# A change to a kernel

A Trainium2 kernel in raw Bass. Each change is traced through the code before it is run; then its result is given, and at the end why.

## The inputs

From the reference program:

~~~python
D_MODEL = 1024
BATCH = 1
SEQ = 256
DEPTH = 2
CHUNK = 64
D_MIX = D_MODEL
HEAD_DIM = 64
LRU_WIDTH = D_MIX // 4
LRU_BLOCKS = 4
LRU_BLOCK_W = LRU_WIDTH // LRU_BLOCKS
LRU_CONV = 4
LRU_C = 8.0
SWA_HEADS = (D_MIX // 4) // HEAD_DIM
SWA_KV_HEADS = 2
SWA_GROUP = SWA_HEADS // SWA_KV_HEADS
SWA_WINDOW = 128
SWA_WIN_CHUNKS = SWA_WINDOW // CHUNK
DIFF_HEADS = (D_MIX // 2) // (2 * HEAD_DIM)
DIFF_VDIM = 2 * HEAD_DIM
Q_BLOCK = 128
REL_BUCKETS = 32
REL_MAX_DIST = 128
N_BIAS_HEADS = SWA_HEADS + DIFF_HEADS
D_FF = 2816
EPS = 1e-6
NEG_INF = -1e30
IN_SPLITS = (
    LRU_WIDTH,
    LRU_WIDTH,
    SWA_HEADS * HEAD_DIM,
    SWA_KV_HEADS * HEAD_DIM,
    SWA_KV_HEADS * HEAD_DIM,
    DIFF_HEADS * 2 * HEAD_DIM,
    DIFF_HEADS * 2 * HEAD_DIM,
    DIFF_HEADS * DIFF_VDIM,
)
D_IN = sum(IN_SPLITS)
IN_OFFSETS = tuple(int(v) for v in np.cumsum(IN_SPLITS)[:-1])
kernel_name = 'hybrid_parallel_heads_streaming_encoder'
~~~

The reference program's inputs, by name, type and shape:

~~~text
x: float32 [1, 256, 1024]
rel_bias: float32 [32, 8]
ffn1_norm_pre: float32 [2, 1024]
ffn1_norm_post: float32 [2, 1024]
ffn1_w_gate: float32 [2, 1024, 2816]
ffn1_w_up: float32 [2, 1024, 2816]
ffn1_w_down: float32 [2, 2816, 1024]
mix_norm_pre: float32 [2, 1024]
mix_norm_post: float32 [2, 1024]
w_in: float32 [2, 1024, 2560]
w_out: float32 [2, 1024, 1024]
lru_conv_w: float32 [2, 4, 256]
lru_conv_b: float32 [2, 256]
lru_w_a: float32 [2, 4, 64, 64]
lru_b_a: float32 [2, 256]
lru_w_x: float32 [2, 4, 64, 64]
lru_b_x: float32 [2, 256]
lru_lambda: float32 [2, 256]
swa_sinks: float32 [2, 4]
diff_lambda_q1: float32 [2, 64]
diff_lambda_k1: float32 [2, 64]
diff_lambda_q2: float32 [2, 64]
diff_lambda_k2: float32 [2, 64]
diff_head_gain: float32 [2, 4, 128]
ffn2_norm_pre: float32 [2, 1024]
ffn2_norm_post: float32 [2, 1024]
ffn2_w_gate: float32 [2, 1024, 2816]
ffn2_w_up: float32 [2, 1024, 2816]
ffn2_w_down: float32 [2, 2816, 1024]
~~~

## The kernel

This version passes the check below. Parts that the changes do not touch are left out, as marked.

~~~python
import math
from contextlib import ExitStack
import numpy as np
import concourse.bass as bass
from concourse import mybir
F32 = mybir.dt.float32
F32R = mybir.dt.float32r
I32 = mybir.dt.int32
ALU = mybir.AluOpType
ACT = mybir.ActivationFunctionType
AX = mybir.AxisListType.X
P = 128
L, S, D, FF = 2, 256, 1024, 2816
NT = S // P
KT = D // P
PAIRS = FF // (2 * P)
UC = 2 * P
HD = 64
# ... lines 19 to 22 left out
RING = 5
# ... lines 24 to 49 left out
PC_CONV = 0
# ... lines 51 to 54 left out
POST, PRE = 0, 1
def stage_unit(s, n):
    l, part = divmod(s, 3)
    return l * LAYER_UNITS + (0, FFN_UNITS, FFN_UNITS + MIX_UNITS)[part] + n
# ... lines 59 to 72 left out
def quarter(s, t, h):
    return 4 * s + 2 * t + h
def xs_number(s, t, h):
    return quarter(s - 1, t, h)
# ... lines 77 to 80 left out
class Chain:
    def __init__(self, eng, sem):
        self.eng, self.sem, self.n = eng, sem, 0
    def link(self, ins):
        self.n += 1
        ins.then_inc(self.sem, 1)
        self.eng.wait_ge(self.sem, self.n)
def program(nc, a, consts, out):
    ctx = ExitStack()
    with ctx:
        def sb(name, shape, dt=F32):
            return ctx.enter_context(nc.sbuf_tensor(name, shape, dt))
        def sem(name):
            return ctx.enter_context(nc.semaphore(name))
        ring_base = (nc.sbuf_base + 31) // 32 * 32
        raw = sb("raw", [P, RING, 2048])
        wlo = nc.alloc_sbuf_tensor_at("wlo", [P, RING, 2048], F32R, offset=ring_base)
        whi = sb("whi", [P, RING, 2048], F32R)
        xT = sb("xT", [P, KT, 2, S], F32R)
        yT = sb("yT", [P, KT, 2, S], F32R)
        x = sb("x", [P, NT, D])
        xs = sb("xs", [P, NT, D])
        junk = sb("junk", [P, D])
        turned_diff = sb("turned_diff", [P, 768])
        gains = sb("gains", [P, 2, D])
# ... lines 106 to 129 left out
        ident = sb("ident", [P, P])
        gain_cols = sb("gain_cols", [P, KT])
# ... lines 132 to 136 left out
        rs = sb("rs", [P, 2, 2])
# ... lines 138 to 141 left out
        UP = ctx.enter_context(nc.psum_tensor("UP", [P, 2048], F32))
        Y = ctx.enter_context(nc.psum_tensor("Y", [P, 2048], F32))
        shifts = nc.dram_tensor("shift_rows", [8, SHIFTS], F32, kind="Internal").ap()
        scratch = nc.dram_tensor("shift_scratch", [8, P, SHIFTS], F32, kind="Internal").ap()
        x_loaded = [[sem(f"x_loaded{t}{h}") for h in range(2)] for t in range(NT)]
        ones_set, gain_loaded, gain_turned, gain_ready = (sem(n) for n in ("ones_set", "gain_loaded", "gain_turned", "gain_ready"))
        scale_ready, scale_spread, gate_scaled, up_scaled = (sem(n) for n in ("scale_ready", "scale_spread", "gate_scaled", "up_scaled"))
        consts_loaded, ident_loaded = sem("consts_loaded"), sem("ident_loaded")
        vec_done, vec_copied, vec_stored, vec_spread, shifted_loaded = (
            sem(n) for n in ("vec_done", "vec_copied", "vec_stored", "vec_spread", "shifted_loaded"))
        bias_ready = sem("bias_ready")
        raw_loaded = [sem(f"raw_loaded{i}") for i in range(RING)]
        first_loaded, first_hi, first_lo = sem("first_loaded"), sem("first_hi"), sem("first_lo")
        hi_ready, lo_ready, unit_used = sem("hi_ready"), sem("lo_ready"), sem("unit_used")
        pre_loaded, post_loaded, params_loaded = sem("pre_loaded"), sem("post_loaded"), sem("params_loaded")
        y_banks, y_squared, y_weighed = sem("y_banks"), sem("y_squared"), sem("y_weighed")
# ... lines 158 to 163 stand in the diff
        gate_tanh, swished = sem("gate_tanh"), sem("swished")
        hid_ready, hid_hi, hid_lo = sem("hid_ready"), sem("hid_hi"), sem("hid_lo")
        first_tile, tile_copied, values_copied = (sem(n) for n in ("first_tile", "tile_copied", "values_copied"))
        keys_turned, keys_copied = sem("keys_turned"), sem("keys_copied")
        scores_done, logits_ready = sem("scores_done"), sem("logits_ready")
        exp_done, weights_ready = sem("exp_done"), sem("weights_ready")
        turned, turned_copied = sem("turned"), sem("turned_copied")
        att_done, att_squared, att_ready = sem("att_done"), sem("att_squared"), sem("att_ready")
        attT_done, mix_hi, mix_lo = sem("attT_done"), sem("mix_hi"), sem("mix_lo")
        sp_abs, sp_exp, sp_ready = sem("sp_abs"), sem("sp_exp"), sem("sp_ready")
        conv_ready, gates_done, gates_tanh = sem("conv_ready"), sem("gates_done"), sem("gates_tanh")
        decay_tanh, decay_sqrt = sem("decay_tanh"), sem("decay_sqrt")
        g_squared, g_cubed, g_tanh, lru_ready = sem("g_squared"), sem("g_cubed"), sem("g_tanh"), sem("lru_ready")
        dve_order, out_done = sem("dve_order"), sem("out_done")
        pad_zero, eps_set = sem("pad_zero"), sem("eps_set")
        block = ctx.enter_context(nc.Block())
        def cols(k, w):
            return w[:, k % RING, :].rearrange("p (k n) -> p k n", k=KT)
        def rows(k, w):
            return w[:, k % RING, :].rearrange("p (k n) -> p k n", k=2)
        def bank(ps, b, lo=0, hi=512):
            return ps[:, 512 * b + lo:512 * b + hi]
        def feature_half(h):
            return slice(HALF * h, HALF * h + HALF)
# ... lines 188 to 197 left out
        ones, gain_rows = att[:, 2, :], att[0:KT, 3, :]
        diagonal, scale_row = att[:, 0:2, :], lg[:, 0, :]
        half_scale, half_square = nw[:, 0, 0:NT], nw[:, 1, 0:NT]
        GAIN_TURNED, SCALE_ROW = bank(Y, 3, 0, KT), bank(Y, 1, 0, S)
        lru_conv = xs[:, 0, 0:512].rearrange("p (t s) -> p t s", t=2)
        lru_decay = xs[:, 0, 512:1024].rearrange("p (t s) -> p t s", t=2)
        lru_tanh = xs[:, 1, :].rearrange("p (g t s) -> p g t s", g=2, t=2)
# ... lines 205 to 209 left out
        SCORE_BANKS = (bank(Y, 0), bank(Y, 1), bank(Y, 2), bank(Y, 3))
        TURN_HI = (bank(UP, 2), bank(UP, 2), UP[:, 0:1024])
        TURN_LO = (bank(UP, 3), bank(UP, 3), bank(UP, 2))
        VALUES = (bank(UP, 2), bank(UP, 2), bank(UP, 0))
        OUT_TURNED = (bank(UP, 3), bank(UP, 3), bank(UP, 3))
        GATES = (bank(UP, 2), bank(UP, 3))
        KEYS = bank(Y, 0)
        @block.sync
        def _(sp):
            def row(t, l):
                return t[l:l + 1, :].rearrange("a n -> (a n)").partition_broadcast(P)
            def load(k, dst, src):
                if k >= RING:
                    sp.wait_ge(unit_used, k - RING + 1)
                sp.dma_start(dst, src).then_inc(raw_loaded[k % RING], 16)
            def load_cols(k, w, l, col):
                load(k, cols(k, raw), w[l].rearrange("(k p) n -> p k n", p=P)[:, :, col:col + UC])
            def load_rows(k, w, l, kt):
                load(k, rows(k, raw), w[l, kt * P:(kt + 2) * P, :].rearrange("(k p) n -> p k n", p=P))
            def load_pre(s):
                if s > 1:
                    sp.wait_ge(xs_ready, xs_number(s - 1, 1, 1) + 1)
                l, part = divmod(s, 3)
                sp.dma_start(gains[:, 0, :], row(a[("ffn1_norm_pre", "mix_norm_pre", "ffn2_norm_pre")[part]], l)).then_inc(pre_loaded, 16)
            def load_post(s):
                if s:
                    sp.wait_ge(y_weighed, 4 * s)
                l, part = divmod(s, 3)
                sp.dma_start(gains[:, 1, :], row(a[("ffn1_norm_post", "mix_norm_post", "ffn2_norm_post")[part]], l)).then_inc(post_loaded, 16)
            def ffn(s, first=0):
                l, part = divmod(s, 3)
                wg, wu, wd = (a[("ffn1_w_" if part == 0 else "ffn2_w_") + n] for n in ("gate", "up", "down"))
                for n, (kind, i) in enumerate(FFN_ORDER):
                    k = stage_unit(s, n)
# ... lines 244 to 278 left out
            for t in range(NT):
                for h in range(2):
                    sp.wait_ge(x_half, quarter(STAGES - 1, t, h) + 1)
# ... lines 282 to 284 left out
        def _(pool):
# ... lines 286 to 288 left out
            def small_parameters(l):
                if l:
                    pool.wait_ge(x_half, quarter(3 * l - 2, 1, 1) + 1)
# ... lines 292 to 324 left out
            for l in range(1, L):
                pool.wait_ge(hi_ready, stage_unit(3 * l - 1, 14))
                small_parameters(l)
        @block.tensor
        def _(pe):
# ... lines 330 to 332 left out
            def keep_clock(n):
                for _ in range(n):
                    nc.tensor.matmul(bank(Y, 1, 0, P), ones, ones, start=True, stop=True)
            def feature_unit(b, k):
                h, o = cols(k, whi), cols(k, wlo)
                pe.wait_ge(hi_ready, k + 1)
                for c in range(2):
                    for kt in range(KT):
                        nc.tensor.matmul(bank(UP, b + c), h[:, kt, c * P:c * P + P], xT[:, kt, :, :].rearrange("p h s -> p (h s)"),
                                         start=kt == 0, stop=False, skip_group_check=True)
                pe.wait_ge(lo_ready, k + 1)
                for c in range(2):
                    for kt in range(KT):
                        mm = nc.tensor.matmul(bank(UP, b + c, S, 2 * S), o[:, kt, c * P:c * P + P], xT[:, kt, 0, :],
                                              start=False, stop=kt == KT - 1, skip_group_check=True)
                mm.then_inc(unit_used, 1)
            def token_rows(k, parts, t, b, first, last):
                h, o = rows(k, whi), rows(k, wlo)
                for n, (act_hi, act_lo) in enumerate(parts):
                    for stat, mov, start, stop in ((act_hi, h, first and n == 0, False), (act_hi, o, False, False),
                                                   (act_lo, h, False, last and n == len(parts) - 1)):
                        mm = nc.tensor.matmul(bank(Y, 2 * t + b), stat[:, t * P:(t + 1) * P],
                                              mov[:, n, 512 * b:512 * b + 512], start=start, stop=stop)
                return mm
            def both_banks(k, parts, t, first=False, steps=range(6)):
                h, o = rows(k, whi), rows(k, wlo)
                for step in steps:
# ... lines 360 to 362 left out
                    for b in range(2):
                        mm = nc.tensor.matmul(bank(Y, 2 * t + b), stat[:, t * P:(t + 1) * P],
                                              mov[:, n, 512 * b:512 * b + 512], start=first and step == 0, stop=False)
                return mm
            def turn(s, t, h):
                src = xs if s else x
                if s:
                    pe.wait_ge(xs_ready, xs_number(s, t, h) + 1)
                else:
                    pe.wait_ge(x_loaded[t][h], 16)
                for kt in range(4 * h, 4 * h + 4):
# ... lines 374 to 380 stand in the diff
                def both(w, kt):
                    return w[:, k % RING:k % RING + 2, UC * kt:UC * kt + UC]
                if t == 0:
                    pe.wait_ge(hi_ready, k + 2)
# ... lines 385 to 398 stand in the diff
                dst, tok = bank(Y, 2 * t, 0, UC), slice(t * P, t * P + P)
                w, level = ((whi, 0), (wlo, 0), (whi, 1))[product]
                if product == 0:
                    pe.wait_ge(hi_ready if half else first_hi, 1)
                    pe.wait_ge(xT_hi, quarter(0, t, half) + 1)
                elif product == 1:
                    pe.wait_ge(lo_ready if half else first_lo, 1)
                else:
                    pe.wait_ge(xT_lo, quarter(0, t, half) + 1)
                first, last = half == product == 0, half == 1 and product == (2 if t else 1)
                for kt in range(4 * half, 4 * half + 4):
                    mm = nc.tensor.matmul(dst, xT[:, kt, level, tok], cols(0, w)[:, kt, :], start=first and kt == 0, stop=last and kt == KT - 1)
                if last:
                    mm.then_inc(unit_used if t else tok_first, 1)
            def second_unit(t):
                dst, tok = bank(Y, 2 * t, UC, 2 * UC), slice(t * P, t * P + P)
                h, o = cols(1, whi), cols(1, wlo)
                pe.wait_ge(hi_ready, 2)
                for part in range(2):
                    for kt in range(KT):
                        nc.tensor.matmul(dst, xT[:, kt, part, tok], h[:, kt, :], start=kt == part == 0, stop=False)
                pe.wait_ge(lo_ready, 2)
                for kt in range(KT):
                    mm = nc.tensor.matmul(dst, xT[:, kt, 0, tok], o[:, kt, :], start=False, stop=kt == KT - 1)
                mm.then_inc(unit_used if t else tok_first, 1)
            def enter_first():
# ... lines 425 to 428 left out
                nc.tensor.transpose(GAIN_TURNED, gain_rows, ident[0:KT, 0:KT]).then_inc(gain_turned, 1)
                turn(0, 0, 0)
                turn(0, 0, 1)
# ... lines 432 to 434 left out
                turn(0, 1, 0)
                turn(0, 1, 1)
# ... lines 437 to 445 left out
                first_unit(1, 1, 2)
                pe.wait_ge(consts_loaded, 32)
                nc.tensor.matmul(UP[0:8, 0:SHIFTS], table[:, :], onehot[:, :], start=True, stop=True).then_inc(vec_done, 1)
                second_unit(0)
                second_unit(1)
                for t in range(NT):
                    pe.wait_ge(scale_ready, t + 1)
                    mm = nc.tensor.matmul(SCALE_ROW[:, t * P:t * P + P], ones, diagonal[:, t, :], start=True, stop=True)
# ... lines 454 to 462 stand in the diff
                def hidden_parts(i):
                    return [(hidden(i)[:, n, 0, :], hidden(i)[:, n, 1, :]) for n in range(2)]
                def hidden_ready(i):
                    pe.wait_ge(hid_lo, hid_number(s, i) + 1)
                def gate_unit(i):
                    k = ffn_unit(s, "gate", i)
                    if i > 1:
                        pe.wait_ge(gate_sum, pair_number(s, i - 1) + 1)
# ... lines 471 to 476 left out
                def turn_first_pair():
                    for t in range(NT):
                        pe.wait_ge(tok_hid, 2 * f + t + 1)
                        for c in range(2):
                            tr = nc.tensor.transpose(bank(Y, 0, S * c + P * t, S * c + P * t + P),
                                                     hid[:, t, c * P:(c + 1) * P], ident[:, :])
                    tr.then_inc(tok_turned, 1)
                pe.wait_ge(xT_lo, quarter(s, 1, 1) + 1)
# ... lines 485 to 507 left out
                for i in TAIL:
# ... lines 509 to 511 left out
                    else:
                        token_rows(k, hidden_parts(i), 1, 0, False, True).then_inc(y_banks, 1)
                        if s + 1 < STAGES:
                            turn(s + 1, 0, 0)
                        token_rows(k, hidden_parts(i), 1, 1, False, True).then_inc(unit_used, 1)
            def scores(l, j):
# ... lines 518 to 525 left out
                def operands(r, part):
# ... lines 527 to 530 left out
                for n in range(4):
                    r, part = n // 2, n % 2
                    q, k = operands(r, part)
                    half = slice(HD * part, HD * part + HD)
                    nc.tensor.matmul(SCORE_BANKS[part][:, S * r:S * r + S], q[half, P:S], k[half, :], start=True, stop=True)
                for n in range(4):
                    r, part = n // 2, n % 2
                    q, k = operands(r, part)
                    half = slice(HD * part, HD * part + HD)
                    mm = nc.tensor.matmul(SCORE_BANKS[2 + part][:, P * r:P * r + P], q[half, 0:P], k[half, 0:P],
                                          start=True, stop=True)
                mm.then_inc(scores_done, 1)
            def turn_keys(l):
                wait_tile_copied(pe, l, U_SWKV, 1)
                pe.wait_ge(logits_ready, 2 * (l * JOBS + JOB_B) + 2)
                for t in range(NT):
                    for h in range(2):
                        tr = nc.tensor.transpose(KEYS[:, S * h + P * t:S * h + P * t + P], kdup[:, t, P * h:P * h + P], ident[:, :])
                tr.then_inc(keys_turned, 1)
            def turn_weights(l, j):
# ... lines 551 to 556 left out
                for m in range(n):
                    tr = nc.tensor.transpose(TURN_LO[j][:, P * m:P * m + P], maps_lo(prob)[:, 4 - n + m, :], ident[:, :])
                tr.then_inc(turned, 1)
# ... lines 560 to 577 left out
            def turn_output(l, j):
                pe.wait_ge(att_ready, l * JOBS + j + 1)
                for t in range(NT):
                    for f in range(2):
                        tr = nc.tensor.transpose(OUT_TURNED[j][:, (2 * f + t) * P:(2 * f + t) * P + P], att[:, 2 * t + f, :],
                                                 ident[:, :])
                tr.then_inc(attT_done, 1)
# ... lines 585 to 591 left out
            def mixer(s):
# ... lines 593 to 618 left out
                pe.wait_ge(xT_lo, quarter(s, 1, 1) + 1)
# ... lines 620 to 669 left out
                turn(s + 1, 0, 0)
# ... lines 671 to 680 left out
        def _(act):
            A = nc.scalar
            def split(k):
                if k >= ALL_UNITS:
                    return
                act.wait_ge(raw_loaded[k % RING], (k // RING + 1) * 16)
                if k >= RING:
                    act.wait_ge(unit_used, k - RING + 1)
                A.activation(whi[:, k % RING, :], raw[:, k % RING, :], ACT.Copy).then_inc(hi_ready, 1)
            def split_first(h):
                act.wait_ge(raw_loaded[0] if h else first_loaded, 16)
                part = slice(1024 * h, 1024 * h + 1024)
                A.activation(whi[:, 0, part], raw[:, 0, part], ACT.Copy).then_inc(hi_ready if h else first_hi, 1)
            def square_y(s, t, b):
                wait_y_bank(act, s - 1, 2 * t + b)
                A.activation(junk[:, feature_half(b)], bank(Y, 2 * t + b), ACT.Square,
                             accum_out=ss[:, t, POST, b:b + 1]).then_inc(y_squared, 1)
            def square_x(s, t, h):
                if s:
                    act.wait_ge(x_half, quarter(s - 1, t, h) + 1)
                else:
                    act.wait_ge(x_loaded[t][h], 16)
                A.activation(junk[:, feature_half(h)], x[:, t, feature_half(h)], ACT.Square,
                             accum_out=ss[:, t, PRE, h:h + 1]).then_inc(x_squared, 1)
            def norm_root(s, t, kind):
                factor = 1.0 if kind == PRE or (s - 1) % 3 == 1 else 0.5
                if kind == POST:
                    act.wait_ge(y_squared, quarter(s - 1, t, 1) + 1)
                else:
                    act.wait_ge(x_squared, quarter(s, t, 1) + 1)
                act.wait_ge(root_base, root_number(s, t, kind) + 1)
                A.activation(root[:, t, kind:kind + 1], ss[:, t, kind, 1:2], ACT.Sqrt, scale=1.0 / (D * factor * factor),
                             bias=base_sum[:, t, kind:kind + 1]).then_inc(root_ready, 1)
            def turned_hi(s, t, h):
                act.wait_ge(xs_turned, quarter(s, t, h) + 1)
                if s == 0:
                    act.wait_ge(gain_ready, 1)
                    for kt in range(4 * h, 4 * h + 4):
                        ins = A.activation(xT[:, kt, 0, t * P:t * P + P], UP[:, 1024 * t + P * kt:1024 * t + P * kt + P], ACT.Copy,
                                           scale=gain_cols[:, kt:kt + 1])
                    ins.then_inc(xT_hi, 1)
# ... lines 722 to 727 stand in the diff
            def enter_first():
                square_x(0, 0, 0)
                turned_hi(0, 0, 0)
                turned_hi(0, 0, 1)
                split_first(0)
                square_x(0, 0, 1)
                norm_root(0, 0, PRE)
                turned_hi(0, 1, 0)
                split_first(1)
                turned_hi(0, 1, 1)
# ... lines 738 to 740 left out
                norm_root(0, 1, PRE)
            def enter(s):
                for t in range(NT):
                    square_y(s, t, 0)
                    if t:
                        turned_hi(s, 0, 0)
                    square_y(s, t, 1)
                    norm_root(s, t, POST)
                    if t:
                        turned_hi(s, 0, 1)
# ... lines 751 to 758 stand in the diff
                    act.wait_ge(hid_ready, pair_number(s, i) + 1)
                    if i >= 4:
                        act.wait_ge(unit_used, ffn_unit(s, "down", i - 4) + 1)
                    A.activation(hidden(i)[:, :, 0, :], hid[:, :, :], ACT.Copy).then_inc(hid_hi, 1)
                def token_tanh(t):
                    if t == 0:
                        act.wait_ge(tok_first, 2 * f + 2)
                    else:
# ... lines 767 to 769 left out
                    A.activation(tanh[:, t, :], bank(Y, 2 * t, 0, UC), ACT.Tanh, scale=half_scale[:, t:t + 1] if s == 0 else 0.5).then_inc(tok_tanh, 1)
                def first_hidden_hi():
                    act.wait_ge(tok_turned, f + 1)
                    A.activation(hidden(0)[:, :, 0, :], bank(Y, 0).rearrange("p (c s) -> p c s", c=2), ACT.Copy).then_inc(hid_hi, 1)
                def gate_parts(i, lead):
                    act.wait_ge(unit_used, ffn_unit(s, "gate", i) + 1)
                    A.activation(gate_small[:, :, :], UP[:, 0:1024].rearrange("p (f c) -> p f c", f=2)[:, :, S:2 * S],
                                 ACT.Copy).then_inc(gate_low, 1)
# ... lines 778 to 781 left out
                    A.activation(tanh[:, :, :], gate[:, :, :], ACT.Tanh, scale=0.5).then_inc(gate_tanh, 1)
                def up_parts(i):
                    act.wait_ge(unit_used, ffn_unit(s, "up", i) + 1)
                    A.activation(up_small[:, :, :], UP[:, 1024:2048].rearrange("p (f c) -> p f c", f=2)[:, :, S:2 * S],
                                 ACT.Copy).then_inc(up_low, 1)
                split(stage_unit(s, 2))
                token_tanh(0)
                split(stage_unit(s, 3))
                token_tanh(1)
                split(stage_unit(s, 4))
                split(stage_unit(s, 5))
# ... lines 793 to 805 left out
            def mixer(s):
                l = s // 3
                def values_copy(t):
                    if t == 0:
                        act.wait_ge(first_tile, l * IN_UNITS + 2)
                    else:
                        act.wait_ge(unit_used, stage_unit(s, 1) + 1)
                    A.activation(dv[:, t, :], bank(Y, 2 * t), ACT.Copy).then_inc(values_copied, 1)
                def tile(u, t):
                    if t:
                        act.wait_ge(unit_used, stage_unit(s, u) + 1)
                    else:
                        act.wait_ge(first_tile, l * IN_UNITS + u + 1)
                    src = bank(UP, t, 0, S)
                    if u == U_SWKV:
                        keys = src[:, 0:P].rearrange("p (h d) -> p h d", h=2).unsqueeze(2).to_broadcast([P, 2, 2, HD])
                        A.activation(kdup[:, t, :].rearrange("p (h c d) -> p h c d", h=2, c=2), keys, ACT.Copy)
                        ins = A.activation(swv[:, t, :], src[:, P:2 * P], ACT.Copy)
                    else:
# ... lines 825 to 827 left out
                        ins = A.activation(dst, src, ACT.Copy)
                    ins.then_inc(tile_copied, 1)
                def keys_copy():
                    act.wait_ge(keys_turned, l + 1)
                    A.activation(swk[:, :, :], KEYS.rearrange("p (h s) -> p h s", h=2), ACT.Copy).then_inc(keys_copied, 1)
                def exps(j, between):
                    act.wait_ge(logits_ready, 2 * (l * JOBS + j) + 1)
                    for m in range(4):
                        A.activation(maps_hi(prob)[:, m, :], maps_hi(logit)[:, m, :], ACT.Exp, scale=-1.0,
                                     bias=sm[:, 2, m:m + 1], accum_out=sm[:, 3, m:m + 1])
                    between()
                    act.wait_ge(logits_ready, 2 * (l * JOBS + j) + 2)
                    for m in range(4):
                        e = A.activation(maps_lo(prob)[:, m, :], maps_lo(logit)[:, m, :], ACT.Exp, scale=-1.0,
                                         bias=sm[:, 2, 4 + m:5 + m], accum_out=sm[:, 3, 4 + m:5 + m])
                    if j == JOB_SWA:
                        e = A.activation(sm[:, 12, :], sm[:, 5, :], ACT.Exp)
                    e.then_inc(exp_done, 1)
                def copy_turned(j):
# ... lines 847 to 851 left out
                    A.activation(probT[:, lo_at:lo_at + n * P], TURN_LO[j][:, 0:n * P], ACT.Copy).then_inc(turned_copied, 1)
                def square_output(j):
                    act.wait_ge(att_done, l * JOBS + j + 1)
                    A.activation(junk[:, 0:512], VALUES[j], ACT.Square).then_inc(att_squared, 1)
                def output_hi(j):
                    act.wait_ge(attT_done, l * JOBS + j + 1)
                    kt = JOB_KT[j]
                    A.activation(yT[:, kt:kt + 2, 0, :], OUT_TURNED[j].rearrange("p (f s) -> p f s", f=2), ACT.Copy).then_inc(mix_hi, 1)
# ... lines 860 to 875 left out
                def decay_root():
                    act.wait_ge(decay_tanh, l + 1)
                    A.activation(lru_sqrt[:, :, :], lru_decay[:, :, :], ACT.Sqrt, scale=-1.0).then_inc(decay_sqrt, 1)
                def sp(n):
                    split(stage_unit(s, n))
# ... lines 881 to 921 left out
                A.activation(lru_gsq[:, :, :], lg[:, :, :], ACT.Square, scale=math.sqrt(0.044715)).then_inc(g_squared, 1)
# ... lines 923 to 925 left out
                A.activation(lru_gtanh[:, :, :], lru_gsq[:, :, :], ACT.Tanh, scale=GELU_C).then_inc(g_tanh, 1)
                copy_turned(JOB_SWA)
                act.wait_ge(lru_ready, l + 1)
                A.activation(yT[:, 0:2, 0, :], lru_out[:, :, :], ACT.Copy).then_inc(mix_hi, 1)
# ... lines 930 to 933 left out
            def small_parameters(l):
                act.wait_ge(sp_abs, l + 1)
                A.activation(sm[:, 8, 0:2], sm[:, 7, 0:2], ACT.Exp, scale=-1.0)
                A.activation(sm[:, 0, 4:6], sm[:, 0, 0:2], ACT.Exp).then_inc(sp_exp, 1)
            act.dma_start(gain_rows, a["ffn1_norm_pre"][0:1, :].rearrange("a (k p) -> (a k) p", p=P)).then_inc(gain_loaded, 16)
            act.dma_start(ident[:, :], consts["ident"][:, :]).then_inc(ident_loaded, 16)
# ... lines 940 to 952 left out
        @block.vector
        def _(dve):
            chain = Chain(dve, dve_order)
            link = chain.link
            V = nc.vector
            def split(k):
                if k >= ALL_UNITS:
                    return
# ... lines 961 to 973 stand in the diff
                part = slice(1024 * h, 1024 * h + 1024)
                V.tensor_tensor(wlo[:, 0, part], raw[:, 0, part], whi[:, 0, part].bitcast(F32), ALU.subtract).then_inc(lo_ready if h else first_lo, 1)
            def rsqrt4(y, sums, scale, eps):
                v, half, w, t = (nw[:, i, 0:4] for i in range(4))
                def times_squared(factor):
                    link(V.tensor_tensor(w, y, y, ALU.mult))
                    link(V.tensor_tensor(w, w, factor, ALU.mult))
                link(V.scalar_tensor_tensor(v, sums, scale, eps, ALU.mult, ALU.add))
                V.tensor_scalar(half, v, -0.5, None, ALU.mult)
# ... lines 983 to 987 left out
                times_squared(half)
                link(V.scalar_tensor_tensor(y, w, 1.5, y, ALU.add, ALU.mult))
            def norm_base(s, t, kind):
                factor = 1.0 if kind == PRE or (s - 1) % 3 == 1 else 0.5
                scale, eps = 1.0 / (D * factor * factor), EPS / (factor * factor)
                if kind == POST:
                    dve.wait_ge(y_squared, quarter(s - 1, t, 0) + 1)
                else:
                    dve.wait_ge(x_squared, quarter(s, t, 0) + 1)
                V.tensor_scalar(base_sum[:, t, kind:kind + 1], ss[:, t, kind, 0:1], scale, eps, ALU.mult, ALU.add).then_inc(root_base, 1)
                link(V.tensor_scalar(half_sum[:, t, kind, 0:1], ss[:, t, kind, 0:1], -0.5 * scale, -0.5 * eps, ALU.mult, ALU.add))
            def norm_scale(s, t, kind):
                factor = 1.0 if kind == PRE or (s - 1) % 3 == 1 else 0.5
                y, w, half = rs[:, t, kind:kind + 1], rw[:, t, kind:kind + 1], half_sum[:, t, kind, 1:2]
                if kind == POST:
                    dve.wait_ge(y_squared, quarter(s - 1, t, 1) + 1)
                else:
                    dve.wait_ge(x_squared, quarter(s, t, 1) + 1)
                V.scalar_tensor_tensor(half, ss[:, t, kind, 1:2], -0.5 / (D * factor * factor), half_sum[:, t, kind, 0:1], ALU.mult, ALU.add)
                dve.wait_ge(root_ready, root_number(s, t, kind) + 1)
                link(V.reciprocal(y, root[:, t, kind:kind + 1]))
                link(V.scalar_tensor_tensor(w, y, half, y, ALU.mult, ALU.mult))
                link(V.scalar_tensor_tensor(y, w, 1.5, y, ALU.add, ALU.mult))
            def weigh_y(s, t, b):
                dve.wait_ge(post_loaded, 16 * s)
                dve.wait_ge(y_squared, quarter(s - 1, t, b) + 1)
                V.tensor_tensor(xs[:, t, feature_half(b)], bank(Y, 2 * t + b), gains[:, 1, feature_half(b)], ALU.mult).then_inc(y_weighed, 1)
            def add_y(s, t, h):
                dve.wait_ge(y_weighed, quarter(s - 1, t, h) + 1)
                part = x[:, t, feature_half(h)]
                V.scalar_tensor_tensor(part, xs[:, t, feature_half(h)], rs[:, t, POST:POST + 1], part, ALU.mult, ALU.add).then_inc(x_half, 1)
            def weigh_x(s, t, h):
                dve.wait_ge(pre_loaded, 16 * s)
# ... lines 1021 to 1026 stand in the diff
                if s == 0:
                    for kt in range(4 * h, 4 * h + 4):
                        ins = V.scalar_tensor_tensor(xT[:, kt, 1, tok], UP[:, 1024 * t + P * kt:1024 * t + P * kt + P], gain_cols[:, kt:kt + 1],
                                                     xT[:, kt, 0, tok].bitcast(F32), ALU.mult, ALU.subtract)
                    ins.then_inc(xT_lo, 1)
                    return
                V.tensor_tensor(xT[:, 4 * h:4 * h + 4, 1, tok], bank(UP, 2 * t + h).rearrange("p (k s) -> p k s", k=4),
                                xT[:, 4 * h:4 * h + 4, 0, tok].bitcast(F32), ALU.subtract).then_inc(xT_lo, 1)
            def post(s, t, between=lambda: None):
                weigh_y(s, t, 0)
                norm_base(s, t, POST)
                between()
                weigh_y(s, t, 1)
# ... lines 1040 to 1050 stand in the diff
                V.tensor_scalar(half_scale[:, t:t + 1], scale, 0.5, None, ALU.mult)
                V.scalar_tensor_tensor(half_square[:, t:t + 1], scale, 0.5, scale, ALU.mult, ALU.mult)
                V.tensor_scalar(diagonal[:, t, :], ident[:, :], scale, None, ALU.mult).then_inc(scale_ready, 1)
            def enter_first():
                dve.wait_ge(gain_turned, 1)
                V.tensor_copy(gain_cols[:, :], GAIN_TURNED).then_inc(gain_ready, 1)
                norm_base(0, 0, PRE)
                dve.wait_ge(gain_ready, 1)
                turned_lo(0, 0, 0)
                turned_lo(0, 0, 1)
                split_first(0)
                first_scale(0)
                turned_lo(0, 1, 0)
                split_first(1)
                turned_lo(0, 1, 1)
                split(1)
                norm_base(0, 1, PRE)
                dve.wait_ge(vec_done, 1)
# ... lines 1069 to 1081 stand in the diff
                f = ffn_number(s)
                def token_hidden(t):
                    dve.wait_ge(tok_tanh, 2 * f + t + 1)
                    half = half_square[:, t:t + 1] if s == 0 else 0.5
                    link(V.scalar_tensor_tensor(gate[:, t, :], tanh[:, t, :], 1.0, bank(Y, 2 * t, 0, UC), ALU.add, ALU.mult))
                    V.scalar_tensor_tensor(hid[:, t, :], gate[:, t, :], half, bank(Y, 2 * t, UC, 2 * UC), ALU.mult, ALU.mult).then_inc(tok_hid, 1)
                def first_hidden_lo():
                    dve.wait_ge(hid_hi, hid_number(s, 0) + 1)
                    V.tensor_tensor(hidden(0)[:, :, 1, :], bank(Y, 0).rearrange("p (c s) -> p c s", c=2),
                                    hidden(0)[:, :, 0, :].bitcast(F32), ALU.subtract).then_inc(hid_lo, 1)
                def hidden_lo(i):
                    dve.wait_ge(hid_hi, hid_number(s, i) + 1)
                    V.tensor_tensor(hidden(i)[:, :, 1, :], hid[:, :, :], hidden(i)[:, :, 0, :].bitcast(F32), ALU.subtract).then_inc(hid_lo, 1)
# ... lines 1095 to 1097 left out
                def gate_parts(i, lead):
# ... lines 1099 to 1103 left out
                    V.tensor_tensor(gate[:, :, :], UP[:, 0:1024].rearrange("p (f c) -> p f c", f=2)[:, :, 0:S],
# ... lines 1105 to 1110 left out
                def up_parts(i):
                    dve.wait_ge(up_low, pair_number(s, i) + 1)
                    V.tensor_tensor(up[:, :, :], UP[:, 1024:2048].rearrange("p (f c) -> p f c", f=2)[:, :, 0:S],
# ... lines 1114 to 1121 left out
                split(stage_unit(s, 2))
                token_hidden(0)
                split(stage_unit(s, 3))
# ... lines 1125 to 1128 left out
                split(stage_unit(s, 4))
                split(stage_unit(s, 5))
# ... lines 1131 to 1176 left out
            def mixer(s):
# ... lines 1178 to 1180 left out
                def softmax_logits(j):
# ... lines 1182 to 1184 left out
                    for level, (maps, keys) in enumerate(((maps_hi, S), (maps_lo, P))):
                        for m in range(4):
                            part, r = divmod(m, 2)
                            head, n = {JOB_A: 4 + r, JOB_B: 6 + r, JOB_SWA: part + 2 * r}[j], 4 * level + m
                            ins = V.tensor_tensor_reduce(maps(logit)[:, m, :], SCORE_BANKS[2 * level + part][:, keys * r:keys * r + keys],
                                                         bias[:, head, S - keys:S], -SCALE, sinks[:, 1, n:n + 1] if j == JOB_SWA else 3.0e38,
                                                         ALU.add, ALU.min, sm[:, 2, n:n + 1])
                        if level and j == JOB_SWA:
                            link(ins)
                            ins = V.tensor_tensor(sm[:, 5, :], sm[:, 2, :], sinks[:, 0, :], ALU.add)
                        ins.then_inc(logits_ready, 1)
                def softmax_weights(j):
# ... lines 1197 to 1202 left out
                    first, second = (sm[:, i, :].rearrange("q (h p r) -> q h p r", h=2, p=2)[:, :, p, :] for i, p in ((3, 0), (4, 1)))
                    link(V.scalar_tensor_tensor(second, first, sm[:, 1, 0:1], second, ALU.mult, ALU.mult))
                    for maps, at in ((maps_hi, 0), (maps_lo, 4)):
                        for h in range(2):
                            ins = V.scalar_tensor_tensor(maps(prob)[:, 2 + h], maps(prob)[:, 2 + h], sm[:, 4, at + 2 + h:at + 3 + h],
                                                         maps(prob)[:, h], ALU.mult, ALU.add)
                    ins.then_inc(weights_ready, 1)
# ... lines 1210 to 1213 left out
                def job_output(j):
                    src = VALUES[j]
                    if j == JOB_SWA:
                        dve.wait_ge(att_done, l * JOBS + j + 1)
                        dve.wait_ge(weights_ready, l * JOBS + j + 1)
                        for t, r in ((0, sm[:, 4, 4:8]), (1, sm[:, 4, 0:4])):
                            ins = V.tensor_tensor(att[:, 2 * t:2 * t + 2, :].rearrange("p r (h d) -> p r h d", d=HD),
# ... lines 1221 to 1223 left out
                        ins.then_inc(att_ready, 1)
# ... lines 1225 to 1229 left out
                    for i in range(4):
                        head = i % 2 + (2 if j == JOB_B else 0)
                        ins = V.scalar_tensor_tensor(att[:, i, :], src[:, P * i:P * i + P], sm[:, 10, i:i + 1],
                                                     hgain[:, P * head:P * head + P], ALU.mult, ALU.mult)
                    ins.then_inc(att_ready, 1)
                def output_lo(n, kt, src):
                    dve.wait_ge(mix_hi, l * OUT_UNITS + n)
                    V.tensor_tensor(yT[:, kt:kt + 2, 1, :], src, yT[:, kt:kt + 2, 0, :].bitcast(F32), ALU.subtract).then_inc(mix_lo, 1)
                def job_lo(j, n):
                    output_lo(n, JOB_KT[j], OUT_TURNED[j].rearrange("p (f s) -> p f s", f=2))
                def conv():
                    wait_tile_copied(dve, l, U_LRU_X, 1)
                    for t in range(2):
                        ins = V.tensor_scalar(lru_conv[:, t, :], lx[:, t, 0:S], par[:, PC_CONV + 4 * t:PC_CONV + 4 * t + 1],
                                              par[:, PC_CB + t:PC_CB + t + 1], ALU.mult, ALU.add)
                    link(ins)
                    for tap in range(1, 4):
                        for t in range(2):
                            c = PC_CONV + 4 * t + tap
                            ins = V.scalar_tensor_tensor(lru_conv[:, t, :], lx[:, t, tap:tap + S], par[:, c:c + 1], lru_conv[:, t, :],
                                                         ALU.mult, ALU.add)
                        if tap < 3:
                            link(ins)
                    ins.then_inc(conv_ready, 1)
# ... lines 1254 to 1258 left out
                def recurrence():
                    dve.wait_ge(decay_sqrt, l + 1)
                    link(V.tensor_tensor(lru_conv[:, :, :], lru_conv[:, :, :], lru_sqrt[:, :, :], ALU.mult))
                    for t in range(2):
                        ins = V.tensor_tensor_scan(lru_out[:, t, :], lru_a[:, t, :], lru_conv[:, t, :], 0.0, ALU.mult, ALU.add)
                    link(ins)
# ... lines 1265 to 1289 left out
                sp(11)
                softmax_logits(JOB_SWA)
                sp(12)
                job_output(JOB_B)
                softmax_weights(JOB_SWA)
                gelu_cube()
                job_lo(JOB_B, 2)
                gelu_gate()
# ... lines 1298 to 1306 stand in the diff
            V.memset(lruw[:, :, :, :], 0.0).then_inc(pad_zero, 1)
            enter_first()
            for s in range(STAGES):
                if s:
                    enter(s)
                if s % 3 == 1:
                    mixer(s)
                else:
                    ffn(s)
            for t in range(NT):
                post(STAGES, t)
def shape_constants():
# ... lines 1319 to 1324 left out
    return {
        "onehot": (np.arange(32)[:, None] == bucket[None, :]).astype(np.float32),
        "ident": np.eye(P, dtype=np.float32),
# ... lines 1328 to 1349 left out
~~~

## The check

Each version is built for the chip and then run in the instruction-level simulator with its race detector on. The run must end, and the outputs must be finite and agree with the reference within bounds. A version can fail by a data race, a semaphore race, a deadlock, NaN or inf, wrong values, a read of memory that it has not written, or a refusal by the build. The simulator fills memory that was never written with NaN and refuses most reads of bytes that still belong to an earlier tile.

## Change 1, to the kernel above

~~~diff
--- before.py
+++ after.py
@@ -158,6 +158,7 @@
         x_half, x_squared = sem("x_half"), sem("x_squared")
         root_base, root_ready = sem("root_base"), sem("root_ready")
         xs_ready, xs_turned, xT_hi, xT_lo = sem("xs_ready"), sem("xs_turned"), sem("xT_hi"), sem("xT_lo")
+        xs_piece, piece_turned, piece_hi = sem("xs_piece"), sem("piece_turned"), sem("piece_hi")
         tok_first, tok_tanh, tok_hid, tok_turned = (sem(n) for n in ("tok_first", "tok_tanh", "tok_hid", "tok_turned"))
         gate_low, up_low = sem("gate_low"), sem("up_low")
         gate_sum, up_sum = sem("gate_sum"), sem("up_sum")
@@ -374,7 +375,15 @@
                     tr = nc.tensor.transpose(UP[:, 1024 * t + P * kt:1024 * t + P * kt + P],
                                              src[:, t, kt * P:(kt + 1) * P], ident[:, :])
                 tr.then_inc(xs_turned, 1)
-            def token_pair(s, t, first_signal):
+            def turn_piece(s, c):
+                if c:
+                    pe.wait_ge(xs_ready, xs_number(s, 1, 0) + 1)
+                else:
+                    pe.wait_ge(xs_piece, s)
+                for kt in range(2 * c, 2 * c + 2):
+                    tr = nc.tensor.transpose(UP[:, 1024 + P * kt:1024 + P * kt + P], xs[:, 1, kt * P:(kt + 1) * P], ident[:, :])
+                tr.then_inc(xs_turned if c else piece_turned, 1)
+            def token_pair(s, t, first_signal, between=lambda n: None):
                 k = stage_unit(s, 0)
                 assert k % RING + 1 < RING
                 tok, dst = slice(t * P, t * P + P), bank(Y, 2 * t).rearrange("p (u n) -> p u n", u=2)
@@ -385,14 +394,22 @@
                     pe.wait_ge(lo_ready, k + 2)
                 for half in range(2):
                     part = range(4 * half, 4 * half + 4)
-                    pe.wait_ge(xT_hi, quarter(s, t, half) + 1)
+                    if t == 0 or half:
+                        pe.wait_ge(xT_hi, quarter(s, t, half) + 1)
                     for kt in part:
+                        if t and kt == 0:
+                            pe.wait_ge(piece_hi, s)
+                        if t and kt == 2:
+                            pe.wait_ge(xT_hi, quarter(s, 1, 0) + 1)
                         nc.tensor.matmul(dst, xT[:, kt, 0, tok], both(whi, kt), start=kt == 0, stop=False)
+                    if t and half == 0:
+                        turn(s, 1, 1)
                     for kt in part:
                         nc.tensor.matmul(dst, xT[:, kt, 0, tok], both(wlo, kt), start=False, stop=False)
                 for kt in range(KT):
                     if kt % 4 == 0:
                         pe.wait_ge(xT_lo, quarter(s, t, kt // 4) + 1)
+                    between(kt)
                     mm = nc.tensor.matmul(dst, xT[:, kt, 1, tok], both(whi, kt), start=False, stop=kt == KT - 1)
                 mm.then_inc(unit_used if t else first_signal, 2)
             def first_unit(t, half, product):
@@ -454,9 +471,10 @@
                 mm.then_inc(scale_spread, 1)
             def enter(s, first_signal):
                 turn(s, 0, 1)
-                token_pair(s, 0, first_signal)
-                for h in range(2):
-                    turn(s, 1, h)
+                def pieces(kt):
+                    if kt >= KT - 2:
+                        turn_piece(s, kt - (KT - 2))
+                token_pair(s, 0, first_signal, pieces)
                 token_pair(s, 1, first_signal)
             def ffn(s):
                 f = ffn_number(s)
@@ -722,6 +740,13 @@
                     return
                 A.activation(xT[:, 4 * h:4 * h + 4, 0, t * P:t * P + P],
                              bank(UP, 2 * t + h).rearrange("p (k s) -> p k s", k=4), ACT.Copy).then_inc(xT_hi, 1)
+            def piece_high(s, c):
+                if c:
+                    act.wait_ge(xs_turned, quarter(s, 1, 0) + 1)
+                else:
+                    act.wait_ge(piece_turned, s)
+                A.activation(xT[:, 2 * c:2 * c + 2, 0, P:2 * P], bank(UP, 2, 256 * c, 256 * c + 256).rearrange("p (k s) -> p k s", k=2),
+                             ACT.Copy).then_inc(xT_hi if c else piece_hi, 1)
             def load_root_table():
                 act.wait_ge(eps_set, 1)
                 A.activation(nw[:, 3, 3:4], epsb[:, :], ACT.Sqrt)
@@ -751,8 +776,9 @@
                     for h in range(2):
                         square_x(s, t, h)
                     norm_root(s, t, PRE)
-                for h in range(2):
-                    turned_hi(s, 1, h)
+                for c in range(2):
+                    piece_high(s, c)
+                turned_hi(s, 1, 1)
             def ffn(s):
                 f = ffn_number(s)
                 def hidden_hi(i):
@@ -961,13 +987,12 @@
                 dve.wait_ge(hi_ready, k + 1)
                 V.tensor_tensor(wlo[:, k % RING, :], raw[:, k % RING, :], whi[:, k % RING, :].bitcast(F32),
                                 ALU.subtract).then_inc(lo_ready, 1)
-            def split_half(k, h):
+            def split_part(k, lo, hi):
                 if k >= ALL_UNITS:
                     return
                 dve.wait_ge(hi_ready, k + 1)
-                part = slice(1024 * h, 1024 * h + 1024)
-                ins = V.tensor_tensor(wlo[:, k % RING, part], raw[:, k % RING, part], whi[:, k % RING, part].bitcast(F32), ALU.subtract)
-                if h:
+                ins = V.tensor_tensor(wlo[:, k % RING, lo:hi], raw[:, k % RING, lo:hi], whi[:, k % RING, lo:hi].bitcast(F32), ALU.subtract)
+                if hi == 2048:
                     ins.then_inc(lo_ready, 1)
             def split_first(h):
                 dve.wait_ge(hi_ready if h else first_hi, 1)
@@ -1021,6 +1046,11 @@
                 dve.wait_ge(x_half, quarter(s - 1, t, h) + 1)
                 V.scalar_tensor_tensor(xs[:, t, feature_half(h)], x[:, t, feature_half(h)], rs[:, t, PRE:PRE + 1],
                                        gains[:, 0, feature_half(h)], ALU.mult, ALU.mult).then_inc(xs_ready, 1)
+            def weigh_piece(s, c):
+                dve.wait_ge(x_half, quarter(s - 1, 1, 0) + 1)
+                part = slice(256 * c, 256 * c + 256)
+                V.scalar_tensor_tensor(xs[:, 1, part], x[:, 1, part], rs[:, 1, PRE:PRE + 1], gains[:, 0, part],
+                                       ALU.mult, ALU.mult).then_inc(xs_ready if c else xs_piece, 1)
             def turned_lo(s, t, h):
                 dve.wait_ge(xT_hi, quarter(s, t, h) + 1)
                 tok = slice(t * P, t * P + P)
@@ -1040,11 +1070,6 @@
                 norm_scale(s, t, POST)
                 for h in range(2):
                     add_y(s, t, h)
-            def pre(s, t):
-                norm_base(s, t, PRE)
-                norm_scale(s, t, PRE)
-                for h in range(2):
-                    weigh_x(s, t, h)
             def first_scale(t):
                 scale = rs[:, t, PRE:PRE + 1]
                 norm_scale(0, t, PRE)
@@ -1069,13 +1094,22 @@
                 V.tensor_scalar(vec[:, :], UP[0:8, 0:SHIFTS], 1.0 / SCALE, None, ALU.mult).then_inc(vec_copied, 1)
                 first_scale(1)
             def enter(s):
-                split_half(stage_unit(s, 1), 0)
+                second = stage_unit(s, 1)
+                split_part(second, 0, 1024)
                 post(s, 0)
-                pre(s, 0)
-                split_half(stage_unit(s, 1), 1)
+                norm_base(s, 0, PRE)
+                split_part(second, 1024, 1536)
+                norm_scale(s, 0, PRE)
+                for h in range(2):
+                    weigh_x(s, 0, h)
+                split_part(second, 1536, 2048)
                 post(s, 1, lambda: turned_lo(s, 0, 0))
                 turned_lo(s, 0, 1)
-                pre(s, 1)
+                norm_base(s, 1, PRE)
+                norm_scale(s, 1, PRE)
+                for c in range(2):
+                    weigh_piece(s, c)
+                weigh_x(s, 1, 1)
                 turned_lo(s, 1, 0)
                 turned_lo(s, 1, 1)
             def ffn(s):
@@ -1298,9 +1332,9 @@
                 output_lo(3, 0, lru_out[:, :, :])
                 sp(13)
                 job_output(JOB_SWA)
-                split_half(stage_unit(s, 14), 0)
+                split_part(stage_unit(s, 14), 0, 1024)
                 job_lo(JOB_SWA, 4)
-                split_half(stage_unit(s, 14), 1)
+                split_part(stage_unit(s, 14), 1024, 2048)
             V.memset(ones, 1.0).then_inc(ones_set, 1)
             V.memset(epsb[:, :], EPS).then_inc(eps_set, 1)
             V.memset(lx[:, :, 0:3], 0.0)
~~~

### Trace

Step 1. The diff, hunk by hunk.
- 158: adds semaphores xs_piece, piece_turned, piece_hi.
- 374: adds PE `turn_piece(s, c)`, two transposes each into UP columns 1024 + P*kt, from xs[:,1]; `token_pair` gains `between`.
- 385: for t = 1, waits on piece_hi and xT_hi move inside the kt loop, and `turn(s, 1, 1)` enters half 0; `between(kt)` enters the low loop.
- 454: `enter` on PE puts the two pieces before kt = 6 and kt = 7 of the low loop of pair 0, and drops the two turns between the pairs.
- 722, 751: ACT `piece_high` copies UP bank 2 in two halves of 256 columns into xT; it replaces turned_hi(s,1,0).
- 961, 1298: `split_half` becomes `split_part(k, lo, hi)` on wlo, lo_ready.
- 1021, 1040, 1069: DVE `weigh_piece` writes xs[:,1,0:256] and [256:512]; `pre` is removed and inlined.

Step 2. split_part. In `enter` the ranges are 0:1024, 1024:1536 and 1536:2048, which cover the slot; only hi == 2048 increments lo_ready, so the count stays one per unit. The mixer's calls are 0:1024 and 1024:2048. Each part waits `hi_ready, k + 1`. No uncovered columns.

Step 3. Counts of the new semaphores. DVE runs `enter(s)` for s = 1, 2, up to the last stage, and each run has one weigh_piece(s,0), so xs_piece reaches s in stage s: 1 at s = 1, 4 at s = 4, 5 at s = 5. PE waits `xs_piece, s`, ACT waits `piece_turned, s`, PE waits `piece_hi, s`. Each has one incrementing engine.
xs_ready still gets four per stage: weigh_x(s,0,0), weigh_x(s,0,1), weigh_piece(s,1), weigh_x(s,1,1). For s = 1, xs_number(1,1,0)+1 = quarter(0,1,0)+1 = 3, the third of these. xs_turned gets turn(0,0), turn(0,1), turn_piece(1), turn(1,1), so quarter(1,1,0)+1 = 7 is piece 1 after the four of stage 0. xT_hi counts likewise. The numbers agree.

Step 4. Is there a cycle? PE stands at kt = 6 of pair 0 until weigh_piece(s,0). Before it, DVE needs turned_lo(s,0,1), which needs xT_hi of quarter (0,1); ACT gives that after norm_root(s,1,POST), from the turn(s,0,1) that PE has already issued. DVE's norm_scale(s,1,PRE) needs root_ready, and ACT reaches that through square_x and x_half, with nothing from pair 0's last matmuls. The lo_ready that PE needs at t = 0 comes from split_part(1536:2048), before post(s,1). In pair 1, turn(s,1,1) needs weigh_x(s,1,1), which DVE issues before any turned_lo of t = 1. No ring closes.

Step 5. Operands and data. weigh_piece reads gains[:,0]; weigh_x(s,0,·), earlier on the same queue, holds `dve.wait_ge(pre_loaded, 16 * s)`. It reads x[:,1,0:512] after `x_half` of (1,0), and that add_y is also the last reader of the old xs columns. norm_scale links its final rs write. The piece columns add up: c = 0 gives kt 0, 1, UP 1024 to 1279; c = 1 gives kt 2, 3, UP 1280 to 1535. piece_high reads bank(UP, 2, 256*c, 256*c+256), the same columns, into xT kt 2c to 2c+1. ACT may read PSUM, and PE writes it. Values would be right.

Step 6. Does pair 1 overwrite Y bank 2 too early? Its first matmul follows piece_hi, hence piece_turned, hence xs_piece, which DVE issues after weigh_y(s,1,0) has read Y bank 2; add_y waits `y_weighed`. ACT's square_y of that bank was waited for through y_squared. Ordered.

Step 7. turn(s,1,1) in the middle of pair 1 writes UP 1024 + P*4 to 2047, which is bank 3. ACT's piece_high(1) and DVE's turned_lo(s,1,0) work on bank 2. Different banks, so no conflict there. The open accumulation is in Y bank 2 and is not touched by a transpose into UP.

Step 8. The two pieces share UP bank 2 on all 128 partitions. What separates ACT's read of piece 0 from PE's write of piece 1?
PE, stage 1: wait xs_piece >= 1; transposes kt 0, 1 into 1024:1280, the last doing piece_turned -> 1; the kt = 6 matmul into Y bank 0; `pe.wait_ge(xs_ready, xs_number(s, 1, 0) + 1)`, i.e. 3; transposes kt 2, 3 into 1280:1536.
ACT: `act.wait_ge(piece_turned, s)`, i.e. 1; activation reading 1024:1280, then piece_hi -> 1.
xs_ready = 3 comes from DVE's weigh_piece(1,1), which waits only on x_half and follows weigh_piece(1,0) on the DVE queue. DVE waits for nothing of piece_high(0). PE's wait on piece_hi first occurs in token_pair(s,1), after turn_piece(s,1).

Step 9. Is there an indirect path? After weigh_piece(s,0), DVE's only wait before weigh_piece(s,1) is the x_half one, already met. The xT_lo waits at kt = 4 precede both pieces. So piece 1's transposes and piece 0's copy are unordered. The addresses are disjoint, yet the Trainium skill's PSUM page says a TensorE write and a ScalarE read on one bank × quadrant collide even at disjoint columns, and that ordering must be by bank, not by address.

Step 10. Could timing hide it? The copy starts once piece_turned is up; PE meanwhile has one 512-column matmul to do and a wait that one 256-column DVE instruction satisfies, an instruction queued right behind the first. The copy carries ScalarE's fixed cost on top of 256 elements. Overlap is likely, and the missing edge is there on every schedule anyway. The replaced code turned all of half 0 before turned_hi(s,1,0) was released, so bank 2 had one writer phase and then one reader phase.

Step 11. The other pairs on bank 2: piece_high(1) follows turn_piece(1) through xs_turned, and DVE's turned_lo(s,1,0) follows piece_high(1) through xT_hi. Those are ordered. Left-out lines might still call `split_half` or `pre`; none printed does.

Step 12. Weighing. Counts, values and progress hold. The one fault found is met at stage 1: PE writes UP bank 2 columns 256 to 511 while ACT may read columns 0 to 255 of that bank. The forecast is a PSUM bank conflict, with a pass only if the detector compares addresses alone.

Verdict before the run: it fails with a data race (chance of passing: 12 in 100).

### Result

The version failed with a data race.

~~~text
PsumBankConflict: PSUM bank conflict (core 0): Activation READ(UP) and the earlier PE WRITE(UP) both use PSUM bank 2, partitions 0-31, and nothing orders them: the earlier instruction is PE instruction #1077 and engine Activation is only synchronized with PE instructions through #1074.
Prior Instruction I-1667 :  PE Matmult out=[dt.float32@UP_set+1408:[[2048, 128], [1, 128]]] in=[dt.float32@ident_set:[[128, 128], [1, 128]], dt.float32@xs_set+1408:[[2048, 128], [1, 128]]] start_tensor_calc=True stop_tensor_calc=True is_transpose=True tile_size=(128, 128) tile_position=(0, 0)  update:S[xs_turned]++1
Current Instruction I-6583 : ACT Activation wait:S[piece_turned]>=1 out=[dt.float32r@xT_set+128:[[4096, 128], [512, 2], [1, 128]]] in=[dt.float32@UP_set+1024:[[2048, 128], [1, 256]], 0, 1, 0] func=ActivationFunctionType.Copy  update:S[piece_hi]++1
~~~

## Trying a fix

Steps 8 and 9 found it: PE #1077, UP+1408, is the kt = 3 transpose of piece 1; the Activation waiting `piece_turned` reads UP+1024 for piece 0 and covers PE only through #1074. The repair must make PE wait for `piece_hi` before piece 1.

~~~diff
--- before.py
+++ after.py
@@ -379,4 +379,5 @@
                 if c:
                     pe.wait_ge(xs_ready, xs_number(s, 1, 0) + 1)
+                    pe.wait_ge(piece_hi, s)
                 else:
                     pe.wait_ge(xs_piece, s)
~~~

With the wait, the read of piece 0 ends before PE writes bank 2 again; the read of piece 1 already follows `xs_turned`. `piece_hi` reaches s in stage s, and `piece_high(s, 0)` needs only piece 0, already issued, and earlier ScalarE work that does not depend on the end of pair 0. So no ring closes. `turn(s, 1, 1)` stays in bank 3. The remaining risk is a second conflict on left-out lines that this one hid. Chance of passing: 90 in 100.

The patched version passed the check.

The pass confirms that the added wait removes the reported conflict and closes no ring; the patched version was not run on a chip. It cures the fault and gives up the overlap of piece 0's copy with piece 1's transposes. "The repair must make PE wait" is too strong: piece 0 could go to UP bank 0, whose last reader, `turned_lo(s, 0, 0)`, is covered by PE's `xT_lo` wait at kt = 0, if `piece_high` and `turned_lo(s, 1, 0)` read it there.

## Why change 1 failed

The rule is the Trainium skill's PSUM page: engines must be kept apart by bank and quadrant, even at disjoint columns. A chip would raise `PSUM_COLLISION` and may return wrong data whenever the two overlap. Before the change all four transposes of the half were done before `turned_hi(s, 1, 0)` was released, so that bank had one writer phase and then one reader phase.

The trace in hindsight. Steps 8 and 9 decided it, and they hold. The result settles the doubt in step 12: the detector compares banks, not only addresses. Steps 3 to 6, on counts, progress, values and Y bank 2, fit the pass of the patched version, which adds one wait to that schedule. How long the overlap in step 10 would last on a chip was not measured.

To carry over. When one PSUM turn is cut into pieces so that a reader can start early, check that the pieces lie in different banks or different quadrants, or that the next TensorE write waits for the reader of the previous piece; disjoint columns of one bank and quadrant are not enough.
